# A change to a kernel

A Trainium2 kernel in Tile for eight cores. Each change is traced through the code before it is run; then its result is given, and at the end why.

## The inputs

From the reference program:

~~~python
D_MODEL = 2048
BATCH = 1
SEQ = 512
DEPTH = 1
RG_WIDTH = D_MODEL // 2
RG_BLOCKS = 16
RG_BLOCK_DIM = RG_WIDTH // RG_BLOCKS
RG_CONV = 4
RG_C = 8.0
ATTN_HEADS = 8
ATTN_HEAD_DIM = 64
ATTN_V_DIM = 2 * ATTN_HEAD_DIM
ATTN_QK_WIDTH = ATTN_HEADS * 2 * ATTN_HEAD_DIM
ATTN_WIDTH = ATTN_HEADS * ATTN_V_DIM
MIX_WIDTH = RG_WIDTH + ATTN_WIDTH
IN_WIDTH = 2 * RG_WIDTH + 2 * ATTN_QK_WIDTH + ATTN_WIDTH
IN_SPLITS = (RG_WIDTH, 2 * RG_WIDTH, 2 * RG_WIDTH + ATTN_QK_WIDTH, 2 * RG_WIDTH + 2 * ATTN_QK_WIDTH)
D_FF = 5632
FFN_CONV = 3
Q_BLOCK = 128
DEEPNORM_ALPHA = (2.0 * DEPTH) ** 0.25
DEEPNORM_BETA = (8.0 * DEPTH) ** -0.25
LN_EPS = 1e-5
RMS_EPS = 1e-5
kernel_name = "hymba_rglru_diffattn_alibi_convffn_deepnorm"
_drawn_inputs = setup_float32
def setup_float32(seed: int = 0) -> dict:
    key = jax.random.key(0)
    ks = jax.random.split(key, 24)
    f32 = jnp.float32
    nrm = lambda k, shape, s: jax.random.normal(k, shape, f32) * s
    a0 = jax.random.uniform(ks[9], (DEPTH, RG_WIDTH), f32, minval=0.9, maxval=0.999)
    return {
        "x": jax.random.normal(ks[0], (BATCH, SEQ, D_MODEL), f32),
        "w_in": nrm(ks[1], (DEPTH, D_MODEL, IN_WIDTH), D_MODEL ** -0.5),
        "rg_conv_w": nrm(ks[2], (DEPTH, RG_CONV, RG_WIDTH), RG_CONV ** -0.5),
        "rg_conv_b": nrm(ks[3], (DEPTH, RG_WIDTH), 0.01),
        "rg_gate_a_w": nrm(ks[4], (DEPTH, RG_BLOCKS, RG_BLOCK_DIM, RG_BLOCK_DIM), RG_BLOCK_DIM ** -0.5),
        "rg_gate_a_b": nrm(ks[5], (DEPTH, RG_WIDTH), 0.01),
        "rg_gate_x_w": nrm(ks[6], (DEPTH, RG_BLOCKS, RG_BLOCK_DIM, RG_BLOCK_DIM), RG_BLOCK_DIM ** -0.5),
        "rg_gate_x_b": nrm(ks[7], (DEPTH, RG_WIDTH), 0.01),
        "rg_lambda": jnp.log(a0) - jnp.log1p(-a0),
        "lam_q1": nrm(ks[10], (DEPTH, ATTN_HEAD_DIM), 0.1),
        "lam_k1": nrm(ks[11], (DEPTH, ATTN_HEAD_DIM), 0.1),
        "lam_q2": nrm(ks[12], (DEPTH, ATTN_HEAD_DIM), 0.1),
        "lam_k2": nrm(ks[13], (DEPTH, ATTN_HEAD_DIM), 0.1),
        "subln_g": 1.0 + nrm(ks[14], (DEPTH, ATTN_V_DIM), 0.02),
        "w_out": nrm(ks[15], (DEPTH, MIX_WIDTH, D_MODEL), MIX_WIDTH ** -0.5 * DEEPNORM_BETA),
        "ln_mix_g": 1.0 + nrm(ks[16], (DEPTH, D_MODEL), 0.02),
        "ln_mix_b": nrm(ks[17], (DEPTH, D_MODEL), 0.02),
        "w_up": nrm(ks[18], (DEPTH, D_MODEL, 2 * D_FF), D_MODEL ** -0.5),
        "ffn_conv_w": nrm(ks[19], (DEPTH, FFN_CONV, 2 * D_FF), FFN_CONV ** -0.5),
        "ffn_conv_b": nrm(ks[20], (DEPTH, 2 * D_FF), 0.01),
        "w_down": nrm(ks[21], (DEPTH, D_FF, D_MODEL), D_FF ** -0.5 * DEEPNORM_BETA),
        "ln_ffn_g": 1.0 + nrm(ks[22], (DEPTH, D_MODEL), 0.02),
        "ln_ffn_b": nrm(ks[23], (DEPTH, D_MODEL), 0.02),
    }
def setup_float32(seed=0):
    import zlib
    import numpy as np
    out = dict(_drawn_inputs(seed))
    spreads = {}
    factors = {'rg_conv_b': 23.838,
     'rg_gate_a_b': 200.0,
     'rg_gate_x_b': 187.259,
     'lam_q1': 8.0,
     'subln_g': 8.0,
     'ln_mix_g': 2.768,
     'ln_mix_b': 2.697,
     'ffn_conv_b': 8.0,
     'ln_ffn_g': 22.619,
     'ln_ffn_b': 23.016,
     'rg_gate_a_w': 3.454}
    for name, (base, spread) in spreads.items():
        noise = np.random.default_rng([zlib.crc32(name.encode()), seed]).standard_normal(out[name].shape)
        drawn = base * np.exp(spread * noise) if base else spread * noise
        out[name] = __import__('jax').numpy.asarray(drawn.astype(out[name].dtype))
    for name, factor in factors.items():
        out[name] = (out[name] * factor).astype(out[name].dtype)
    return out
def setup_inputs():
    return {k: jnp.asarray(v).astype(jnp.bfloat16) for k, v in setup_float32(0).items()}
~~~

## The kernel

This version passes the check below.

~~~python
import math
from contextlib import ExitStack
import concourse.bass as bass
from concourse import mybir
ALL = [list(range(8))]
BF = mybir.dt.bfloat16
F32 = mybir.dt.float32
A = mybir.AluOpType
AF = mybir.ActivationFunctionType
AX = mybir.AxisListType
P = 128
S = 512
D = 2048
KT = D // P
RGW = 1024
DFF = 5632
FC = DFF // 8
ALPHA = 2.0 ** 0.25
LAM_INIT = 0.8 - 0.6 * math.exp(0.0)
EPS = 1e-5
ALPHA_HI = 1.1875
def input_shard_spec():
    return {"w_down": (None, ("core_a", "core_b", "hbm"), None)}
class Plan:
    HOP = 0.2
    SLACK = 0.4
    HOLD = 0.2
    PHASE = 8.76
    def __init__(self):
        self.free = dict.fromkeys(("pe", "ve", "sc", "gp"), 0.0)
        self.now = self.end = 0.0
        self.events = {}
        self.table = None
        self.ticks = {}
        self.filler = None
        self.rows = P
        self.chains = []
        self.slots = {"ps": [0.0] * 7, "cvo": [0.0] * 3, "part": [0.0] * 2, "a4": [0.0]}
    def get(self, n=1, pool="ps"):
        slots = self.slots[pool]
        while len(slots) < n:
            yield (pool, n)
        slots.sort()
        for _ in range(n):
            self.now = max(self.now, slots.pop(0))
    def put(self, n=1, pool="ps"):
        self.slots[pool] += [self.end] * n
    def stream(self, cols, share):
        tick = int((max(self.now, self.free["pe"]) + self.PHASE) / 3.413)
        self.ticks[tick] = self.ticks.get(tick, 0) + cols * share
        def busy(t):
            return self.ticks.get(t, 0) >= 3060
        rate = 0.833 if not busy(tick - 1) else 0.513 if busy(tick - 2) else 0.417
        return rate * cols / 1000
    def op(self, eng, cost):
        start = max(self.now, self.free[eng])
        self.free[eng] = start + cost
        self.end = max(self.end, start + cost)
    def add(self, gen, rank=0):
        self.chains.append([gen, rank, self.free["pe"], None])
    def signal(self, name, delay=0.0):
        self.events[name] = max(self.now, self.end) + delay
    def at(self, name, when):
        self.events[name] = when
    def step(self, ch):
        self.now = self.end = ch[2]
        try:
            w = next(ch[0])
        except StopIteration:
            self.chains.remove(ch)
            return
        if w == "go":
            ch[2] = self.free["pe"]
        elif w is not None:
            ch[3] = w
            ch[2] = max(ch[2], self.end)
        else:
            ch[2] = self.end + self.HOP
    def run(self, last):
        while last not in self.events:
            ready = []
            for ch in self.chains:
                if isinstance(ch[3], tuple):
                    pool, n = ch[3]
                    if len(self.slots[pool]) < n:
                        continue
                    ch[2] = max(ch[2], sorted(self.slots[pool])[n - 1] + self.HOP)
                    ch[3] = None
                elif ch[3] is not None:
                    if ch[3] not in self.events:
                        continue
                    ch[2] = max(ch[2], self.events[ch[3]] + self.HOP)
                    ch[3] = None
                ready.append(ch)
            assert ready, f"nothing can run before {last}"
            t = self.free["pe"]
            busy = max(self.free["ve"], self.free["sc"]) - (0.6 if "ag1" in self.events else self.SLACK)
            soon = [ch for ch in ready if ch[1] < 1 and t < ch[2] < t + self.HOLD]
            when = []
            for ch in ready:
                w = max(ch[2], busy) if 1 <= ch[1] < 10 else ch[2]
                if 1 <= ch[1] < 10:
                    w = max([w] + [c[2] + 0.01 for c in soon if c[1] < ch[1]])
                when.append(w)
            can = [ch for ch, w in zip(ready, when) if w <= t]
            if not can:
                while self.filler and self.free["pe"] + 0.35 < min(when):
                    self.now = 0.0
                    self.filler()
                self.free["pe"] = min(when)
                continue
            low = min(ch[1] for ch in can)
            self.step(min((ch for ch in can if ch[1] == low), key=lambda ch: ch[2] if low < 5 else 0))
class Planned:
    TABLES = {"Exp": 0, "Tanh": 0, "Sqrt": 3, "Gelu_apprx_tanh": 11, "Ln": 5}
    def __init__(self, plan, key, eng):
        self.plan, self.key, self.eng, self.prev = plan, key, eng, None
    def __getattr__(self, name):
        fn = getattr(self.eng, name)
        if not callable(fn) or name.startswith("dma"):
            return fn
        def call(*a, **k):
            res = fn(*a, **k)
            out = a[0] if a else k["out"]
            src = a[1] if len(a) > 1 else out
            n = math.prod(out.shape[1:])
            if name == "tensor_reduce":
                n = math.prod(src.shape[1:])
            if self.key == "pe":
                if src.dtype == F32 and name == "matmul":
                    n = 4 * max(n, 64)
                cost = self.plan.stream(max(n, 40), src.shape[0] / P)
                if src.shape[0] != self.plan.rows:
                    cost += 0.1
                    self.plan.rows = src.shape[0]
            elif self.key == "ve":
                cost = 0.07 + 0.00104 * n * (2 if name == "tensor_tensor_scan" else 1)
                if name == "scalar_tensor_tensor" and n > 100:
                    cost += 0.06
                ins_ = [x for x in list(a[1:]) + list(k.values()) if hasattr(x, "tensor")]
                if any(x.tensor.name == self.prev for x in ins_):
                    self.plan.now = max(self.plan.now, self.plan.free["ve"] + 0.12)
                self.prev = out.tensor.name
                if name == "tensor_copy" and src.dtype == BF:
                    cost = 0.07 + 0.00052 * n
                if name == "tensor_tensor" and out.dtype == BF and src.dtype == BF:
                    cost = 0.07 + 0.00052 * n
            elif self.key == "sc":
                cost = 0.13 + 0.0007 * n + (0.1 if k.get("accum_out") is not None else 0)
                cost += 0.05 * (k.get("bias") is not None) + 0.09 * (not isinstance(k.get("scale", 1.0), float))
                tab = self.TABLES.get(getattr(a[2], "name", ""), None) if name == "activation" else None
                if tab is not None and tab != self.plan.table:
                    self.plan.table = tab
                    cost += 1.28
            else:
                cost = 0.05 + 0.00085 * n if name == "memset" else 0.35 + 0.0013 * n if n == 256 else 0.5
            self.plan.op(self.key, cost)
            self.plan.last = res.ins.name
            if self.key == "pe":
                self.plan.lastpe = res.ins.name
            return res
        return call
def kernel(tc, ins, outs):
    nc = tc.nc
    out = outs[0]
    pid = nc.partition_id()
    plan = Plan()
    sy = nc.sync
    ve, sc, gp, pe = (Planned(plan, k, e) for k, e in
                      (("ve", nc.vector), ("sc", nc.scalar), ("gp", nc.gpsimd), ("pe", nc.tensor)))
    with (
        tc.sbuf_pool(name="const", bufs=1) as cp,
        tc.sbuf_pool(name="wts", bufs=1) as wp,
        tc.sbuf_pool(name="acts", bufs=1) as ap,
        tc.sbuf_pool(name="work", bufs=2) as wk,
        tc.sbuf_pool(name="mem", bufs=1) as mp,
        tc.psum_pool(name="psum", bufs=1) as pp,
    ):
        keep = ExitStack()
        keepall = ExitStack()
        E = mybir.EngineType
        keepall.enter_context(tc.manual_schedule(engines={E.PE, E.Activation, E.DVE, E.Pool}))
        W0 = 63520
        places, top = {}, W0
        size = {BF: 2, F32: 4}
        def mt(shape, dt, name, off, bufs=1):
            return mp.tile(list(shape), dt, name=name, offset=off, bufs=bufs)
        def work(name, cols, dt, bufs=1):
            nonlocal top
            if name not in places:
                places[name] = top
                top += cols * size[dt] * bufs
            return mp.tile([P, cols], dt, name=name, offset=places[name], bufs=bufs)
        xrow = [mt([P, D], BF, f"xrow{t}", 4096 * t) for t in range(4)]
        xv = ins["x"][0, :, :].rearrange("(t p) f -> p t f", p=P)
        wi = [mt([P, KT, P], BF, f"wi{b}", 16384 + 4096 * b) for b in range(5)]
        wiv = ins["w_in"][0, :, :].rearrange("(t p) f -> p t f", p=P)
        wo = wp.tile([P, 2, D], BF, name="wo")
        FW = (384, 320)
        wu = [[wp.tile([P, KT, FW[fh]], BF, name=f"wu{fh}{c}") for c in range(2)] for fh in range(2)]
        wuv = ins["w_up"][0, :, :].rearrange("(t p) (c f) -> p t c f", p=P, c=2)
        wdv = ins["w_down"][0, :, :]
        RX, RG, Q, K, V = range(5)
        flight = []
        def behind(dma, depth=3):
            if len(flight) >= depth:
                tc.add_manual_dep(dma.ins, flight[-depth].ins.name,
                                  mybir.DependencyInfo(mybir.DependencyClass.Sync, mybir.DependencyReason.DATA))
            flight.append(dma)
        def load_wi(b):
            behind(sy.dma_start(out=wi[b][:], in_=wiv[:, :, bass.ds(pid * P + b * RGW, P)]))
        for q in range(2):
            behind(sy.dma_start(out=xrow[0][:, 1024 * q:1024 * q + 1024], in_=xv[:, 0, 1024 * q:1024 * q + 1024]))
        for t in range(1, 4):
            behind(sy.dma_start(out=xrow[t][:], in_=xv[:, t, :]))
        load_wi(K)
        load_wi(Q)
        load_wi(RX)
        load_wi(V)
        load_wi(RG)
        xres = ap.tile([P, 4, 256], BF, name="xres")
        for t in range(4):
            sy.dma_start(
                out=xres[:, t, :],
                in_=ins["x"][0, bass.ds(pid * 16 + t * P, 16), :].rearrange("p (g c) -> (p g) c", g=8),
            )
        for j in range(2):
            behind(sy.dma_start(out=wo[:, j, :], in_=ins["w_out"][0, bass.ds(pid * P + j * RGW, P), :]))
        def load_wu(fh, c, dq):
            return sy.dma_start(
                out=wu[fh][c][:, 4 * dq:4 * dq + 4, :],
                in_=wuv[:, 4 * dq:4 * dq + 4, c, bass.ds(pid * FC + 384 * fh, FW[fh])],
            )
        for c in range(2):
            for dq in range(4):
                behind(load_wu(0, c, dq))
        def after(dma, name):
            tc.add_manual_dep(dma.ins, name,
                              mybir.DependencyInfo(mybir.DependencyClass.Sync, mybir.DependencyReason.DATA))
            return dma
        idf = cp.tile([P, P], F32, name="idf")
        idb = cp.tile([P, P], BF, name="idb")
        gp.memset(idf[:], 1.0)
        gp.affine_select(out=idf[:], in_=idf[:], compare_op=A.is_equal, fill=0.0, base=0,
                         pattern=[[-1, P]], channel_multiplier=1)
        gp.tensor_copy(idb[:], idf[:])
        hT = [ap.tile([P, KT, 258], BF, name=f"hT{h}") for h in range(2)]
        hrow = [ap.tile([P, 256], F32, name=f"hrow{t}") for t in range(4)]
        mrv = [ap.tile([P, 8, 256], BF, name=f"mrv{t}") for t in range(4)]
        ve.memset(hT[0][:, :, 0:2], 0.0)
        cc = keep.enter_context(tc.collective(
            replica_groups=ALL, sems=12, shared_outs=[t[:] for t in hT + mrv]))
        sems = iter(cc.sems)
        ident = {}
        for nm, dt, val in (("ahi", BF, ALPHA_HI), ("alo", BF, ALPHA - ALPHA_HI), ("af", F32, ALPHA)):
            ident[nm] = cp.tile([P, P], dt, name=nm)
            ve.tensor_scalar(ident[nm][:], idf[:], val, None, A.mult)
        vrow = cp.tile([9, P], BF, name="vrow")
        frow = cp.tile([4, 11 * P], BF, name="frow")
        gb8 = cp.tile([8, 4, 256], BF, name="gb8")
        lqk = cp.tile([P, 4, 64], BF, name="lqk")
        wst = cp.tile([P, 2, 64], BF, name="wst")
        wab = cp.tile([P, P], BF, name="wab")
        wxb = cp.tile([P, P], BF, name="wxb")
        mine = bass.ds(pid * P, P)
        for i, nm in enumerate(["ln_mix_g", "ln_mix_b", "ln_ffn_g", "ln_ffn_b"]):
            sc.dma_start(out=gb8[:, i, :], in_=ins[nm][0, :].rearrange("(g c) -> g c", g=8))
        gp.dma_start(out=vrow[0:4, :], in_=ins["rg_conv_w"][0, :, mine])
        for i, nm in enumerate(["rg_conv_b", "rg_gate_a_b", "rg_gate_x_b", "rg_lambda"]):
            gp.dma_start(out=vrow[4 + i:5 + i, :], in_=ins[nm][0:1, mine])
        gp.dma_start(out=vrow[8:9, :], in_=ins["subln_g"][0:1, :])
        for i, nm in enumerate(["rg_gate_a_w", "rg_gate_x_w"]):
            gp.dma_start(out=wst[:, i, :],
                         in_=ins[nm][0, bass.ds(pid * 2, 2), :, :].rearrange("a i j -> (a i) j"))
        mneg = cp.tile([P, P], BF, name="mneg")
        gp.memset(mneg[:], 0.0)
        gp.affine_select(out=mneg[:], in_=mneg[:], compare_op=A.is_ge, fill=-1e30, base=0,
                         pattern=[[-1, P]], channel_multiplier=1)
        bones = cp.tile([P, P], F32, name="bones")
        sel = cp.tile([8, P], BF, name="sel")
        gp.tensor_copy(sel[:].rearrange("g (a b) -> g a b", b=8),
                       idf[0:8, 0:8].unsqueeze(1).to_broadcast([8, 16, 8]))
        sel16 = cp.tile([16, P], BF, name="sel16")
        gp.tensor_copy(sel16[:].rearrange("p (a b) -> p a b", b=8),
                       idf[0:16, 0:16].unsqueeze(2).to_broadcast([16, 16, 8]))
        perm = cp.tile([P, P], BF, name="perm")
        gp.tensor_copy(perm[:].rearrange("k (p g) -> k p g", g=8), idf[:].rearrange("k (g p) -> k p g", g=8))
        kp = mt([P, S], F32, "kp", 53248)
        al = cp.tile([P, S], BF, name="al")
        on64 = cp.tile([P, P], BF, name="on64")
        gp.memset(kp[:], 0.0)
        for r in (0, 64):
            gp.iota(kp[r:r + 1, :], pattern=[[P, 4], [0, P]], base=0, channel_multiplier=0,
                    allow_small_or_imprecise_dtypes=True)
            gp.iota(kp[r + 32:r + 33, :], pattern=[[0, 4], [1, P]], base=0, channel_multiplier=0,
                    allow_small_or_imprecise_dtypes=True)
        gp.memset(on64[:], 1.0)
        slt = cp.tile([P, 8], F32, name="slt")
        for h in range(8):
            ve.memset(slt[:, h:h + 1], 2.0 ** -(h + 1))
        slope = cp.tile([P, 1], F32, name="slope")
        ve.tensor_copy(slope[:], slt[:, bass.ds(pid, 1)])
        for i, nm in enumerate(["lam_q1", "lam_k1", "lam_q2", "lam_k2"]):
            sc.dma_start(out=lqk[:, i, :], in_=ins[nm][0:1, :].to_broadcast([P, 64]))
        cw = ins["ffn_conv_w"][0, :, :].rearrange("k (c f) -> k c f", c=2)
        cb = ins["ffn_conv_b"][0:1, :].rearrange("k (c f) -> k c f", c=2)
        for r, n, src in ((0, 3, cw), (3, 1, cb)):
            sc.dma_start(out=frow[r:r + n, 0:1280].rearrange("k (c f) -> k c f", c=2),
                         in_=src[:, :, bass.ds(pid * FC, 640)])
            sc.dma_start(out=frow[r:r + n, 1280:1408].rearrange("k (c f) -> k c f", c=2),
                         in_=src[:, :, bass.ds(pid * FC + 640, 64)])
        ve.memset(wab[:], 0.0)
        ve.memset(wxb[:], 0.0)
        mhalf = cp.tile([P, 1], F32, name="mhalf")
        ve.memset(mhalf[:], -0.5)
        zeps = cp.tile([P, 2], F32, name="zeps")
        ve.memset(zeps[:, 0:1], 0.0)
        ve.memset(zeps[:, 1:2], EPS)
        tiny = cp.tile([P, 1], F32, name="tiny")
        ve.memset(tiny[:], 1e-30)
        xT = [mt([P, KT, 256], BF, f"xT{h}", 36864 + 8192 * h) for h in range(2)]
        qT = mt([P, S], BF, "qT", 55296)
        kT = mt([P, S], BF, "kT", 56320)
        vv = mt([P, 4, P], BF, "vv", 57344)
        rgx = mt([P, S + 4], BF, "rgx", 58368)
        hst = mt([P, S], F32, "hst", 59424)
        mixT = mt([P, 2, S], BF, "mixT", 61472)
        ve.memset(rgx[:, 0:4], 0.0)
        def psum(shape, dt=F32):
            return pp.tile(list(shape), dt, name="ps", tag="ps", bufs=7)
        warm = pp.tile([P, P], F32, name="warm")
        def filler():
            pe.matmul(warm[:], idb[:], idb[:], start=True, stop=True)
        nlam = None
        def columns():
            pv = psum([P, 9], BF)
            pe.transpose(pv[:], vrow[:], idb[0:9, 0:9])
            vcol = cp.tile([P, 9], F32, name="vcol")
            ve.tensor_copy(vcol[:], pv[:])
            for i, w in enumerate((wab, wxb)):
                for j in range(2):
                    ve.tensor_copy(w[64 * j:64 * j + 64, 64 * j:64 * j + 64], wst[64 * j:64 * j + 64, i, :])
            ve.tensor_scalar(al[:], kp[:], slope[:], None, A.mult)
            dg = cp.tile([P, 4, P], BF, name="dg")
            for k in range(4):
                ve.tensor_scalar(dg[:, k, :], idb[:], vcol[:, k:k + 1], None, A.mult)
            t = cp.tile([P, 6], F32, name="lst")
            lam = vcol[:, 7:8]
            sc.activation(t[:, 0:1], lam, AF.Abs)
            sc.activation(t[:, 1:2], t[:, 0:1], AF.Exp, scale=-1.0)
            sc.activation(t[:, 2:3], t[:, 1:2], AF.Ln, bias=1.0)
            ve.tensor_scalar(t[:, 3:4], lam, 0.0, 4.0, A.min, A.mult)
            ls = cp.tile([P, 3], F32, name="ls")
            ve.scalar_tensor_tensor(ls[:, 0:1], t[:, 2:3], -4.0, t[:, 3:4], A.mult, A.add)
            ve.tensor_scalar(ls[:, 1:2], ls[:, 0:1], -1.0, None, A.mult)
            ve.tensor_scalar(ls[:, 2:3], ls[:, 0:1], 2.0, None, A.mult)
            sg = cp.tile([P, 1], F32, name="sg")
            ve.tensor_scalar(sg[:], vcol[:, 8:9], 1.0 - LAM_INIT, None, A.mult)
            hb2 = cp.tile([P, 2], F32, name="hb2")
            ve.tensor_scalar(hb2[:], vcol[:, 5:7], 0.5, None, A.mult)
            return vcol, dg, ls, sg, hb2
        def lam_chain():
            nonlocal nlam
            yield "lam"
            pr = cp.tile([P, 2, 64], F32, name="lpr")
            l4 = lqk[:].rearrange("p (a b) d -> p a b d", b=2)
            ve.tensor_tensor(pr[:], l4[:, :, 0, :], l4[:, :, 1, :], A.mult)
            lsum = cp.tile([P, 2], F32, name="lsum")
            ve.tensor_reduce(lsum[:], pr[:], axis=AX.X, op=A.add)
            yield
            le = cp.tile([P, 2], F32, name="le")
            sc.activation(le[:], lsum[:], AF.Exp)
            yield
            nlam = cp.tile([P, 1], F32, name="nlam")
            ve.tensor_tensor(nlam[:], le[:, 1:2], le[:, 0:1], A.subtract)
            ve.tensor_scalar(nlam[:], nlam[:], LAM_INIT, None, A.subtract)
            plan.signal("nlam")
        def conv_columns():
            pf = psum([P, 44], BF)
            for t in range(11):
                pe.transpose(pf[:, 4 * t:4 * t + 4], frow[:, P * t:P * t + P], idb[0:4, 0:4])
            fcol = cp.tile([P, 44], F32, name="fcol")
            ve.tensor_copy(fcol[:], pf[:])
            return fcol
        def ln_vectors():
            pb = psum([P, P])
            pe.matmul(pb[:], sel16[:], sel16[:], start=True, stop=True)
            ve.tensor_scalar(bones[:], pb[:], 1.0 / D, None, A.mult)
            gb = cp.tile([P, 4, 256], F32, name="gb")
            for i in range(2):
                pg = psum([P, 512])
                pe.matmul(pg[:], sel[:], gb8[:, 2 * i:2 * i + 2, :], start=True, stop=True)
                sc.copy(gb[:, 2 * i:2 * i + 2, :], pg[:])
            return gb
        def transpose_x(t):
            for hh in range(2):
                yield f"x{t}" if t else "x0" + "ab"[hh]
                yield from plan.get()
                pt = psum([P, 8, P], BF)
                for j in range(8):
                    pe.transpose(pt[:, j, :], xrow[t][:, (8 * hh + j) * P:(8 * hh + j + 1) * P], idb[:])
                dst = xT[t // 2][:, 8 * hh:8 * hh + 8, t % 2 * P:t % 2 * P + P]
                if True:
                    ve.tensor_copy(dst, pt[:])
                else:
                    sc.copy(dst, pt[:])
                plan.put()
                yield "go"
            plan.signal(f"xT{t}")
        def proj(b, half):
            yield f"wi{b}"
            yield f"xT{2 * half + 1}"
            yield from plan.get()
            ps = psum([P, 256])
            for kt in range(KT):
                pe.matmul(ps[:], wi[b][:, kt, :], xT[half][:, kt, :],
                          start=(kt == 0), stop=(kt == KT - 1))
                if kt % 2 and kt < KT - 1:
                    yield "go"
            return ps
        def proj_v(half):
            yield f"wi{V}"
            yield f"xT{2 * half + 1}"
            yield from plan.get()
            ps = psum([P, 2, P])
            for i in range(2):
                for kt in range(KT):
                    t = 2 * half + i
                    pe.matmul(ps[:, i, :], xT[half][:, kt, i * P:i * P + P], wi[V][:, kt, :],
                              start=(kt == 0), stop=(kt == KT - 1))
                    if kt % 4 == 3:
                        yield "go"
            yield
            sc.copy(vv[:, 2 * half:2 * half + 2, :], ps[:])
            plan.put()
            plan.signal(f"v{half}")
        def proj_k(half):
            ps = yield from proj(K, half)
            yield
            ve.tensor_copy(kT[:, 256 * half:256 * half + 256], ps[:])
            plan.put()
            plan.signal(f"k{half}")
        def proj_q(half):
            ps = yield from proj(Q, half)
            yield
            sc.activation(qT[:, 256 * half:256 * half + 256], ps[:], AF.Copy, scale=0.125)
            plan.put()
            plan.signal(f"q{half}")
            yield
        def proj_rx(half):
            s0 = 256 * half
            ps = yield from proj(RX, half)
            yield
            sc.copy(rgx[:, 4 + s0:4 + s0 + 256], ps[:])
            plan.put()
            plan.signal(f"rx{half}")
            yield
        def proj_gate(half):
            ps = yield from proj(RG, half)
            yield
            g = work("g", 256, F32)
            ve.tensor_copy(g[:], ps[:])
            plan.put()
            gates[half] = g
            plan.signal(f"rg{half}")
            yield
        def rg_chain(half):
            s0 = 256 * half
            yield "cols"
            yield f"rx{half}"
            yield from plan.get()
            pc = psum([P, 256])
            for k in range(4):
                pe.matmul(pc[:], dg[:, k, :], rgx[:, 1 + k + s0:1 + k + s0 + 256],
                          start=(k == 0), stop=(k == 3))
            yield
            u = work("u", 256, BF)
            sc.activation(u[:], pc[:], AF.Identity, bias=vcol[:, 4:5])
            plan.put()
            yield
            yield from plan.get()
            pr = psum([P, 512])
            pe.matmul(pr[:, 0:256], wab[:], u[:], start=True, stop=True)
            pe.matmul(pr[:, 256:512], wxb[:], u[:], start=True, stop=True)
            yield
            th = work("th", 256, F32)
            ig = work("ig", 256, F32)
            sc.activation(th[:], pr[:, 0:256], AF.Tanh, bias=hb2[:, 0:1], scale=0.5)
            sc.activation(ig[:], pr[:, 256:512], AF.Tanh, bias=hb2[:, 1:2], scale=0.5)
            plan.put()
            yield
            iu = work("iu", 256, F32)
            ve.scalar_tensor_tensor(iu[:], ig[:], 1.0, u[:], A.add, A.mult)
            tl = work("tl", 256, F32)
            a = work("a", 256, F32)
            e2 = work("e2", 256, F32)
            sc.activation(tl[:], th[:], AF.Tanh, scale=ls[:, 1:2], bias=ls[:, 1:2])
            sc.activation(e2[:], th[:], AF.Exp, scale=ls[:, 2:3], bias=ls[:, 2:3])
            yield
            ve.scalar_tensor_tensor(e2[:], e2[:], 1.0, tl[:], A.add, A.mult)
            sc.activation(a[:], th[:], AF.Exp, scale=ls[:, 0:1], bias=ls[:, 0:1])
            yield
            yield f"tanh{half}"
            sc.activation(e2[:], e2[:], AF.Sqrt, scale=0.25, bias=tiny[:])
            yield
            ve.tensor_tensor(e2[:], e2[:], iu[:], A.mult)
            init = 0.0 if half == 0 else hst[:, s0 - 1:s0]
            ve.tensor_tensor_scan(hst[:, s0:s0 + 256], a[:], e2[:], init, A.mult, A.add)
            yield
            yield (f"gate{half}")
            ve.scalar_tensor_tensor(mixT[:, 0, s0:s0 + 256], hst[:, s0:s0 + 256], 0.5, ggs[half][:], A.mult, A.mult)
            plan.signal(f"lru{half}")
        def gate_chain(half):
            yield (f"rg{half}")
            g = gates[half]
            x2 = work("x2", 256, F32)
            c = math.sqrt(2.0 / math.pi)
            sc.activation(x2[:], g[:], AF.Square)
            yield
            ve.scalar_tensor_tensor(x2[:], x2[:], 1.0 / 0.044715, g[:], A.add, A.mult)
            yield
            sc.activation(x2[:], x2[:], AF.Tanh, scale=c * 0.044715)
            plan.signal(f"tanh{half}", -plan.HOP)
            yield
            gg = work("gg", 256, F32)
            ve.scalar_tensor_tensor(gg[:], x2[:], 1.0, g[:], A.add, A.mult)
            ggs[half] = gg
            plan.signal(f"gate{half}")
        def attn(i):
            W = (i + 1) * P
            q0 = i * P
            half = i // 2
            yield "cols"
            yield f"q{half}"
            yield f"k{half}"
            if i % 2:
                yield f"soft{i - 1}"
            pss, pbuf, sm = [], [], []
            yield from plan.get(2)
            pss = [psum([P, 512]) for c in range(2)]
            rows = [slice(64 * c, 64 * c + 64) for c in range(2)]
            for c in range(2):
                pe.matmul(pss[c][:, 0:W], qT[rows[c], q0:q0 + P], kT[rows[c], 0:W], start=True, stop=False)
            yield "go"
            for c in range(2):
                pe.matmul(pss[c][:, 0:W], on64[rows[c], :], al[rows[c], 0:W], start=False, stop=False)
            yield "go"
            for c in range(2):
                pe.matmul(pss[c][:, q0:W], idb[:], mneg[:], start=False, stop=True)
            yield
            for c in range(2):
                ps = pss[c]
                mx = wk.tile([P, 1], F32, name=f"mx{c}")
                ve.tensor_reduce(mx[:], ps[:, 0:W], axis=AX.X, op=A.max, negate=True)
                yield
                pb = work(f"pb{c}", 512, F32, 2)
                s = wk.tile([P, 1], F32, name=f"sm{c}")
                sc.activation(pb[:, 0:W], ps[:, 0:W], AF.Exp, bias=mx[:], accum_out=s[:])
                pbuf.append(pb)
                sm.append(s)
                if c == 0:
                    plan.end = plan.free["ve"] - plan.HOP
                yield
            plan.signal(f"soft{i}")
            plan.put(2)
            yield "nlam"
            rr = wk.tile([P, 3], F32, name="rr")
            ve.reciprocal(rr[:, 0:1], sm[0][:])
            ve.reciprocal(rr[:, 1:2], sm[1][:])
            ve.scalar_tensor_tensor(rr[:, 2:3], rr[:, 1:2], sm[0][:], nlam[:], A.mult, A.mult)
            wb = work("wb", 512, BF, 2)
            ve.scalar_tensor_tensor(wb[:, 0:W], pbuf[1][:, 0:W], rr[:, 2:3], pbuf[0][:, 0:W], A.mult, A.add)
            yield
            yield from plan.get()
            pt = psum([P, 4, P], BF)
            for kb in range(i + 1):
                pe.transpose(pt[:, kb, :], wb[:, kb * P:kb * P + P], idb[:])
            yield
            wT = work("wT", 4 * P, BF, 2)[:].rearrange("p (a b) -> p a b", a=4)
            ve.tensor_copy(wT[:, 0:i + 1, :], pt[:, 0:i + 1, :])
            plan.put()
            yield
            yield f"v{half}"
            yield from plan.get()
            po = psum([P, P])
            for kb in range(i + 1):
                pe.matmul(po[:], wT[:, kb, :], vv[:, kb, :], start=(kb == 0), stop=(kb == i))
            yield
            sq = work("sq", P, F32)
            ss = wk.tile([P, 2], F32, name="ss")
            sc.activation(sq[:], po[:], AF.Square, scale=rr[:, 0:1], accum_out=ss[:, 0:1])
            yield
            ve.tensor_scalar(ss[:, 0:1], ss[:, 0:1], 1.0 / P, EPS, A.mult, A.add)
            yield
            gp.tensor_tensor(ss[:, 1:2], ss[:, 0:1], mhalf[:], A.pow)
            yield
            ob = work("ob", P, BF, 2)
            ve.tensor_scalar(ob[:], po[:], rr[:, 0:1], ss[:, 1:2], A.mult, A.mult)
            plan.put()
            yield
            yield from plan.get()
            pq = psum([P, P], BF)
            pe.transpose(pq[:], ob[:], idb[:])
            yield
            ve.tensor_scalar(mixT[:, 1, q0:q0 + P], pq[:], sg[:], None, A.mult)
            plan.put()
            plan.signal(f"attn{i}")
        def evict(dst, src, i):
            if i % 2 == 0:
                sc.copy(dst, src)
            else:
                ve.tensor_copy(dst, src)
        def out_proj(t):
            yield (f"lru{t // 2}")
            yield (f"attn{t}")
            yield "wo"
            yield from plan.get(1, "part")
            yield "go"
            pb = wk.tile([P, D], BF, name="part", tag="part", bufs=2)
            for j in range(4):
                yield from plan.get()
                ps = psum([P, 512])
                for k in range(2):
                    pe.matmul(ps[:], mixT[:, k, t * P:t * P + P], wo[:, k, 512 * j:512 * j + 512],
                              start=(k == 0), stop=(k == 1))
                yield "go"
                plan.now = plan.free["pe"]
                evict(pb[:, 512 * j:512 * j + 512], ps[:], j)
                plan.put()
            last = plan.last
            yield
            scatter_rows(mrv[t], pb)
            plan.put(1, "part")
            if t == 1:
                for dq in range(4):
                    behind(load_wu(1, 0, dq) if dq else after(load_wu(1, 0, dq), last), 2)
            plan.signal(f"sent{t}")
            plan.signal(f"out{t}", 2.4)
        def send(dst, src, **how):
            sem = next(sems)
            inc = cc.remote_dma_broadcast_einops(dst, src, remote_sem=sem, **how)
            cc.wait_inc(sem, inc, acquire=[dst])
        def scatter_rows(dst, pb):
            send(dst[:], pb[:], rearrange="R (S p) (g c) -> S (p g) R c", sizes=dict(p=16, g=8))
        def fold_pe(ps, rv, how):
            for r in range(8):
                pe.matmul(ps[:], how[:], rv[:, r, :], start=False, stop=(r == 7))
        def fold_dve(rv):
            a4 = mt([P, 4, 256], F32, "a4", 40960)
            ve.tensor_tensor(a4[:], rv[:, 0:4, :], rv[:, 4:8, :], A.add)
            ve.tensor_tensor(a4[:, 0:2, :], a4[:, 0:2, :], a4[:, 2:4, :], A.add)
            ve.tensor_tensor(a4[:, 0, :], a4[:, 0, :], a4[:, 1, :], A.add)
            return a4[:, 0, :]
        def layernorm(ps, res, sm, gi, dst):
            y = wk.tile([P, 256], F32, name="y")
            st = [wk.tile([P, 1], F32, name=f"st{i}") for i in range(2)]
            ysq = wk.tile([P, 256], F32, name="ysq")
            yield from plan.get()
            pm = psum([P, 2])
            pe.matmul(pm[:], idf[:], zeps[:], start=True, stop=False)
            if ps is not None:
                ve.tensor_scalar(y[:], ps[:], 1.0, 0.0, A.mult, A.add, accum_out=st[0][:])
                yield
                sc.activation(ysq[:], ps[:], AF.Square, accum_out=st[1][:])
                plan.put()
            else:
                ve.scalar_tensor_tensor(y[:], res, ALPHA, sm, A.mult, A.add, accum_out=st[0][:])
                plan.put(1, "a4")
                yield
                sc.activation(ysq[:], y[:], AF.Square, accum_out=st[1][:])
                yield
            pe.matmul(pm[:, 0:1], bones[:], st[0][:], start=False, stop=False)
            if ps is not None:
                yield
            pe.matmul(pm[:, 1:2], bones[:], st[1][:], start=False, stop=True)
            mv = wk.tile([P, 4], F32, name="mv")
            ve.tensor_copy(mv[:, 0:1], pm[:, 0:1])
            yield
            ve.scalar_tensor_tensor(mv[:, 2:3], mv[:, 0:1], mv[:, 0:1], pm[:, 1:2], A.mult, A.subtract,
                                    reverse1=True)
            plan.put()
            yield
            gp.tensor_tensor(mv[:, 3:4], mv[:, 2:3], mhalf[:], A.pow)
            ve.scalar_tensor_tensor(y[:], y[:], mv[:, 0:1], gb[:, gi, :], A.subtract, A.mult)
            yield
            ve.scalar_tensor_tensor(dst, y[:], mv[:, 3:4], gb[:, gi + 1, :], A.mult, A.add)
            yield
        def mix_norm(t):
            yield "gb"
            if t < 2:
                yield f"sent{t}"
                yield from plan.get()
                ps = psum([P, 256])
                for nm in ("ahi", "alo"):
                    pe.matmul(ps[:], ident[nm][:], xres[:, t, :], start=(nm == "ahi"), stop=False)
                yield f"out{t}"
                fold_pe(ps, mrv[t], idb)
                yield
                yield from layernorm(ps, None, None, 0, hrow[t][:])
            else:
                yield f"out{t}"
                yield from plan.get(1, "a4")
                fold = fold_dve(mrv[t])
                yield
                yield from layernorm(None, xres[:, t, :], fold, 0, hrow[t][:])
            yield from plan.get()
            pt = psum([P, 2, P])
            for j in range(2):
                pe.transpose(pt[:, j, :], hrow[t][:, j * P:j * P + P], idf[:])
            yield
            hb = wk.tile([P, KT, 16], BF, name="hb")
            ve.tensor_copy(hb[:].rearrange("d (g j) p -> d j p g", j=2),
                           pt[:].rearrange("d j (p g) -> d j p g", g=8))
            plan.put()
            if t == 1:
                for dq in range(4):
                    behind(load_wu(1, 1, dq) if dq else after(load_wu(1, 1, dq), plan.last), 2)
            c0 = 2 + t % 2 * P
            for q in range(2):
                send(hT[t // 2][:, 8 * q:8 * q + 8, c0:c0 + P].rearrange("d t (r s) -> d t r s", r=8),
                     hb[:, 8 * q:8 * q + 8, :], repeat="R d t s -> S d t R s")
            plan.signal(f"ag{t}", 2.4)
        def conv(ps, col, dst, tmp_dt=F32):
            t = mt([P, 256], F32, "cv", 10240, 3)
            sc.activation(t[:], ps[:, 2:258], AF.Identity, bias=col[3], scale=col[2])
            ve.scalar_tensor_tensor(t[:], ps[:, 1:257], col[1], t[:], A.mult, A.add)
            ve.scalar_tensor_tensor(dst, ps[:, 0:256], col[0], t[:], A.mult, A.add)
        def fcols(c, t):
            q = 4 * (10 if t == 5 else 5 * c + t)
            return [fcol[:, q + k:q + k + 1] for k in range(4)]
        def up(t, half, n):
            if half == 1 or n < 3:
                yield from plan.get(1, "cvo")
            place = 13312 + 1024 * (n % 3) if half == 1 or n < 3 else 45056 + 1024 * (n - 3)
            o = []
            for c in range(2 if t < 5 else 1):
                yield from plan.get()
                ps = psum([P, 258])
                for kt in range(KT):
                    lhs = wu[t // 3][c][:, kt, t % 3 * P:t % 3 * P + P] if t < 5 else \
                        wu5[:, kt, :, :].rearrange("p c f -> p (c f)")
                    pe.matmul(ps[:], lhs, hT[half][:, kt, :], start=(kt == 0), stop=(kt == KT - 1))
                    if kt % 2:
                        yield "go"
                plan.now = plan.free["pe"]
                o.append(mt([P, 256], BF, f"cvo{c}_{place}", place + 512 * c))
                conv(ps, fcols(c, t), o[c][:])
                plan.put()
                yield "go"
            plan.add(post(t, half, o, n), 1 if half == 0 else 0)
        def post(t, half, o, n):
            if half == 0:
                yield "attn3"
                yield "lru1"
            else:
                yield
            gt = wk.tile([P, 256], BF, name="gt")
            sl = slice(256 * half, 256 * half + 256)
            r = P if t < 5 else 64
            sc.activation(gt[0:r, :], o[0][0:r, :], AF.Gelu_apprx_tanh)
            yield
            if t < 5:
                ve.tensor_tensor(act[:, t, sl], gt[:], o[1][:], A.mult)
            else:
                for r in range(2):
                    ve.tensor_tensor(act5[64 * r:64 * r + 64, sl], gt[0:64, :], o[0][64:128, :], A.mult)
            if half == 1 or n < 3:
                plan.put(1, "cvo")
            plan.signal(f"act{half}{t}")
        def down(t):
            yield from plan.get(1, "part")
            pb = wk.tile([P, D], BF, name="part", tag="part", bufs=2)
            sl = slice(t * P, t * P + P)
            def part(j, ks):
                cs = slice(512 * j, 512 * j + 512)
                for n, k in enumerate(ks):
                    pe.matmul(pss[j][:], act[:, k, sl], wd[:, k, cs], start=False, stop=(k == 4))
                    if n % 2 or k == 4:
                        yield "go"
                if ks[-1] == 4:
                    plan.now = plan.free["pe"]
                    evict(pb[:, cs], pss[j][:], 0 if t == 3 else j)
                    plan.put()
                    if t == 3 and j:
                        b, g = ((0, 4), (4, 2), (6, 2))[j - 1]
                        send(frv[t][16 * b:16 * b + 16 * g], pb[:, 256 * b:256 * b + 256 * g],
                             rearrange="R (S p) (g c) -> S (g p) R c", sizes=dict(p=16, g=g))
                        plan.signal(f"sent3{j}")
            h = t // 2
            yield f"act{h}5"
            yield from plan.get(4)
            pss = [psum([P, 512]) for j in range(4)]
            for j in range(4):
                rows = slice(64 * (j % 2), 64 * (j % 2) + 64)
                pe.matmul(pss[j][:], act5[rows, sl], wd5[rows, 512 * j:512 * j + 512], start=True, stop=False)
            yield "go"
            for k in range(3):
                yield f"act{h}{k}"
            yield from part(0, (0, 1, 2))
            yield from part(1, (0, 1, 2))
            for k in (3, 4):
                yield f"act{h}{k}"
            for j, ks in ((0, (3, 4)), (1, (3, 4)), (2, (0, 1, 2, 3, 4)), (3, (0, 1, 2, 3, 4))):
                yield from part(j, ks)
            yield "late"
            plan.now = max(plan.free["ve"], plan.free["sc"])
            if t < 3:
                scatter_rows(frv[t], pb)
            plan.put(1, "part")
            plan.signal(f"down{t}", 2.4 if t < 3 else 1.7)
        def final_norm(t):
            ob = wk.tile([P, 256], BF, name="fo")
            if t == 3:
                yield "sent32"
                yield from plan.get()
                ps = psum([P, 256])
                pe.matmul(ps[:], ident["af"][:], hrow[t][:], start=True, stop=False)
                yield f"down{t}"
                fold_pe(ps, frv[t], perm)
                yield
                yield from layernorm(ps, None, None, 2, ob[:])
            else:
                yield f"down{t}"
                yield from plan.get(1, "a4")
                fold = fold_dve(frv[t])
                yield
                yield from layernorm(None, hrow[t][:], fold, 2, ob[:])
            n = 4 if t == 3 else 2
            for h in range(n):
                rows = slice(P // n * h, P // n * h + P // n)
                send(fin[t][rows], ob[rows], repeat="R q c -> S q R c")
                sy.dma_start(
                    out=out[0, t * P:t * P + P, :].rearrange("(r h p) (g c) -> h (p g) r c", r=8, h=n, g=8)[h],
                    in_=fin[t][rows])
            plan.signal(f"fin{t}")
        gates, ggs = {}, {}
        for ev, when in (("x0a", 2.9), ("x0b", 3.6), ("x1", 5.4), ("x2", 7.0), ("x3", 8.6),
                         ("wi3", 11.9), ("wi2", 14.9), ("wi0", 17.8), ("wi4", 20.7), ("wi1", 23.6), ("wo", 27.5),
                         ("vecs", 9.7), ("lam", 10.0), ("gb8", 10.0), ("frow", 15.2)):
            plan.at(ev, when)
        for key in plan.free:
            plan.free[key] = 0.0
        vcol, dg, ls, sg, hb2 = [None] * 5
        def setup():
            nonlocal vcol, dg, ls, sg, hb2
            yield "vecs"
            yield from plan.get()
            vcol, dg, ls, sg, hb2 = columns()
            plan.put()
            plan.signal("cols")
        def setup2():
            nonlocal gb, fcol
            yield "gb8"
            yield from plan.get(3)
            gb = ln_vectors()
            plan.put(3)
            plan.signal("gb")
            yield "frow"
            yield from plan.get()
            fcol = conv_columns()
            plan.put()
            yield "go"
        gb = fcol = None
        mains = [transpose_x(0), transpose_x(1), proj_k(0), transpose_x(2), transpose_x(3), proj_q(0),
                 proj_rx(0), proj_v(0), proj_gate(0), proj_k(1), proj_q(1), proj_rx(1), proj_v(1),
                 proj_gate(1)]
        for i, g in enumerate(mains):
            plan.add(g, 10 + i)
        plan.add(setup(), 5)
        plan.add(lam_chain())
        plan.add(setup2(), 9)
        for half in range(2):
            r = 2 * half
            plan.add(rg_chain(half), r)
            plan.add(gate_chain(half), r)
            plan.add(attn(2 * half), r)
            plan.add(attn(2 * half + 1), r)
            for t in (2 * half, 2 * half + 1):
                plan.add(out_proj(t), 0.5 * half + 0.1 * (t % 2))
                plan.add(mix_norm(t), 0.5 * half)
        wd = wd5 = act = act5 = wu5 = None
        def late_loads(last):
            nonlocal wd
            yield "rg1"
            yield "v1"
            yield "ag1"
            wd = mt([P, 5, D], BF, "wd", 16384)
            for k in range(6):
                d = sy.dma_start(out=wd[:, k, :], in_=wdv[P * k:P * k + P, :]) if k < 5 else None
                if k < 2:
                    after(d, last)
                if d is not None:
                    behind(d, 2)
                    continue
                for r in range(2):
                    v = [w.rearrange("p (a b c) -> p a b c", b=2, c=512)[:, :, r, :] for w in
                         (wd5[64 * r:64 * r + 64, :], wdv[640:704, :])]
                    behind(sy.dma_start(out=v[0], in_=v[1]), 2)
            for q in range(4):
                for c in range(2):
                    gp.tensor_copy(wu5[:, 4 * q:4 * q + 4, c, :], wu[1][c][:, 4 * q:4 * q + 4, 256:320])
                    yield
        def blanks():
            nonlocal act, act5, wu5, wd5
            yield "rg0"
            act = mt([P, 5, S], BF, "act", 4096)
            act5 = mt([P, S], BF, "act5", 9216)
            wu5 = mt([P, KT, 2, 64], BF, "wu5", 0)
            wd5 = mt([P, D], BF, "wd5", 36864)
        def ups(half):
            yield f"ag{2 * half + 1}"
            for n, t in enumerate((0, 1, 2, 5, 3, 4)):
                if half == 0 and n == 1:
                    ve.tensor_copy(hT[1][:, :, 0:2], hT[0][:, :, 256:258])
                    plan.add(late_loads(plan.lastpe), 0)
                yield from up(t, half, n)
            plan.signal(f"up{half}")
        plan.add(blanks(), 1)
        plan.add(ups(0), 20)
        plan.op("pe", 1.7)
        plan.filler = filler
        def rest():
            yield "up0"
            yield from down(0)
            yield from down(1)
            yield from ups(1)
            yield from down(2)
            yield from down(3)
        plan.add(rest(), 20)
        plan.run("ag3")
        keep.close()
        frv = [mt([P, 8, 256], BF, f"frv{t}", off) for t, off in enumerate((45056, 49152, 53248, 57344))]
        fin = [mt([P, 8, 256], BF, f"fin{t}", W0 + 4096 * t) for t in range(4)]
        late = ExitStack()
        cc = late.enter_context(tc.collective(
            replica_groups=ALL, sems=16, shared_outs=[t[:] for t in frv + fin]))
        sems = iter(cc.sems)
        plan.at("late", 0.0)
        for t in range(4):
            plan.add(final_norm(t))
        plan.run("fin3")
        late.close()
        keepall.close()
~~~

## The check

Each version is built for the chip and then run in the instruction-level simulator with its race detector on. The run must end, and the outputs must be finite and agree with the reference within bounds. A version can fail by a data race, a semaphore race, a deadlock, NaN or inf, wrong values, a read of memory that it has not written, or a refusal by the build. The simulator fills memory that was never written with NaN and refuses most reads of bytes that still belong to an earlier tile. Tile gives a tile its slot at its first write; tiles of one tag take their slots in the order in which the code first writes them, while other ready work may be reordered; a deadlock over slots is found when the kernel is built.

## Change 1, to the kernel above

~~~diff
--- before.py
+++ after.py
@@ -94,7 +94,7 @@
                 ready.append(ch)
             assert ready, f"nothing can run before {last}"
             t = self.free["pe"]
-            busy = max(self.free["ve"], self.free["sc"]) - (0.6 if "ag1" in self.events else self.SLACK)
+            busy = max(self.free["ve"], self.free["sc"]) - (2.0 if "ag1" in self.events else self.SLACK)
             soon = [ch for ch in ready if ch[1] < 1 and t < ch[2] < t + self.HOLD]
             when = []
             for ch in ready:
~~~

### Trace

1. The diff has one hunk. In `Plan.run`, the slack subtracted in `busy` once "ag1" is in `self.events` goes from 0.6 to 2.0. No tile, bank, semaphore, tag, shape or index is edited. What can move is the order in which chains are stepped, which under `tc.manual_schedule` is the issue order on PE, Activation, DVE and Pool.

2. Which chains use `busy`? `w = max(ch[2], busy) if 1 <= ch[1] < 10 else ch[2]`. After "ag1" this concerns `rg_chain(1)`, `gate_chain(1)`, `attn(2)` and `attn(3)` at rank 2, if unfinished, and the half-0 `post` chains at rank 1. `setup` (5) and `setup2` (9) precede "ag1", because `mix_norm` waits for "gb" and attention for "cols". `blanks` waits for "rg0", also earlier. Norms, `out_proj` and half-1 posts have rank below 1, and `ups` and `rest` rank 20; they shift only indirectly.

3. Can half-0 and half-1 users of a one-buffer `work` tile (`g`, `u`, `gg`, `e2`) now cross? "ag1" needs "out1", hence "lru0" and "attn1". `lru0` is signalled after the read of `ggs[0]`. The new value acts only once the half-0 RG-LRU readers and attn(1) have been issued; nothing in half 0 is left to cross.

4. Can `attn(2)` and `attn(3)` overrun? `pb0`, `pb1`, `wb`, `wT` and `ob` have two buffers, as have `rr`, `ss`, `mx` and `sm`. With two blocks, each holds one. `sq` has one, but only its writes exist, both on ScalarE. This closes by count.

5. PSUM: does earlier stepping oversubscribe tag "ps"? Each user runs `plan.get()` before `psum(...)` and `plan.put()` after issuing its last reader. `run` skips a chain when `len(self.slots[pool]) < n`. The seven slots are therefore counted in issue order whatever `busy` says, and a new tile waits only for readers already issued.

6. The `cvo` regions: `up` takes a slot for n = 0, 1, 2 and `post` returns it after the multiply. For n = 3, 4, 5 the addresses are 45056, 46080 and 47104, each used once in half 0. No reuse can precede its reader.

7. `gt` is uncounted: `wk.tile([P, 256], BF, name="gt")` has two buffers, and a yield separates the Gelu from its DVE multiply. Could three Gelus be issued before the first multiply? Suppose three posts were pending at time t with ScalarE free. Gelu 0 costs 0.13 + 0.18 + 1.28 = 1.59, so its multiply is due at t + 1.79. With slack 2.0, `busy` is t − 0.41, then t − 0.10 after the second Gelu, so a third is issued. It would wait for multiply 0. An intervening `conv` would put a DVE instruction, dependent on a later ScalarE instruction, ahead of multiply 0: a cycle.

8. Step 7 needs three pending posts. Under 0.6 the same three posts would be stepped near t, t + 0.99 and t + 1.30, still before t + 1.79. The slack is thus not what prevents it; the number pending decides.

9. How many pend? A post is added after each `up`: 32 matmuls of 258 columns at about 0.108 µs, near 3.4 µs. It waits for "attn3" and "lru1". `wi` loads are planned done by 23.6, so half-1 work fills PE while out_proj(0), out_proj(1), two 2.4 µs transfers and a layernorm lead to "ag1". It should largely finish before the first `up` does. Then each post meets set events alone, and its multiply follows roughly 1.8 µs after the Gelu is issued, or sooner without a table load, within one `up`. If some attention remains, more slack lets it step earlier, which shortens the backlog. The full planned clock is not summed here, so this is a likelihood.

10. Does an early Gelu read `o` before it is written? The post is added after the `conv` calls of its `up` are issued, and Tile adds the semaphore waits. The write to `act` over `xrow` likewise follows issued readers. Remote sends take semaphores with `next(sems)` in issue order: 4 scatters and 8 gathers still make 12.

11. Weighing: the edit is a scheduling constant. The riskiest access is a third `gt` write before the first multiply. The spacing of about 3.4 µs between posts most likely closes it, with a deadlock as the alternative. A pass is forecast.

Verdict before the run: it passes the check (chance of passing: 84 in 100).

### Result

The version passed the check.

## Why change 1 passed

A near version deadlocked:

~~~text
concourse.bass_interp.DeadlockException: Deadlock detected!
Tile cvo1_47104_1395 (needed by I-1399, InstTensorScalarPtr from kernel.py::123) is waiting for a slot of tag 'offset=47616 bytes=512 bufs=1 align_bytes=32' of pool 'mem' (bufs=1); live tiles on the bytes of that tag's free slots: frv0_1381.
If tiles on the same bytes must be live at the same time, give one of them other bytes, for example with offset= or a larger ring window.
Core 0, ins I-1411, InstTensorTensor from kernel.py::123 deadlocked waiting for instruction I-1399, InstTensorScalarPtr from kernel.py::123 to complete in instruction I-1411
[cut]
~~~

From that version to this one:

~~~diff
--- before.py
+++ after.py
@@ -95,5 +95,5 @@
             assert ready, f"nothing can run before {last}"
             t = self.free["pe"]
-            busy = max(self.free["ve"], self.free["sc"]) - (1.2 if "ag1" in self.events else self.SLACK)
+            busy = max(self.free["ve"], self.free["sc"]) - (2.0 if "ag1" in self.events else self.SLACK)
             soon = [ch for ch in ready if ch[1] < 1 and t < ch[2] < t + self.HOLD]
             when = []
~~~

The weakest place is not `gt` but bytes used by two phases. `up` puts the last three half-0 outputs at `45056 + 1024 * (n - 3)`, so n = 5 has `cvo1` at 47104 + 512 = 47616. After `plan.run("ag3")`, `frv` places `frv0` at 45056: 8 × 256 × 2 = 4096 bytes, up to 49152, covering all of them. The planner lets mix_norm(3) signal "ag3" without waiting for `ups(0)`; nothing in `run` requires "up0" first.

The near version shows the bad order. Tile `cvo1_47104_1395` waits for the bytes at 47616 while `frv0_1381` is live. The lower id and the code place of `frv` indicate that "ag3" came before that last half-0 output was written. The blocked InstTensorTensor, I-1411, is likely the multiply in `post`.

The only differing line is `busy`: 1.2 there, 2.0 here. That slack decides when ranks 1 to 9 are stepped, and so whether the half-0 convolutions are issued before "ag3". With 0.6 and 2.0 the order comes out right; with 1.2 it does not. The protection is the planned clock, not a dependency. Why the middle value loses is not pinned by the message. The rule comes from the code and the message: one set of bytes holds one live tile.

On a chip. No chip run of this version is shown, and a pass in the simulator leaves that open.

The trace in hindsight. The pass was reached by a wrong cause: step 9 decided it from `gt` spacing, and no step examined `frv0`.

Step 6: "No reuse can precede its reader" is false in general. `frv0` covers 45056 to 49152, and in the near version it is live before `cvo1_47104` is written.

Step 9: "after each `up`: 32 matmuls" is false for t = 5, where one pass of `c` gives 16, near 1.7 µs.

Step 3: "nothing in half 0 is left to cross" is too strong: "ag1" needs "attn1", which needs only "soft0" of `attn(0)`. The two-block count of step 4 leans on the same claim and is not proved either.

Step 2: that `setup2` must precede "ag1" is not established. "gb" is signalled before `conv_columns()`, which waits for "frow"; only the planned clock puts that last part ahead of "ag1".

Step 9 also rested on an unsummed clock. The result settles that no `gt` cycle arises at 2.0.

To carry over. When a scheduling constant changes in a kernel with hand-set offsets, list the tiles of different phases that share bytes, and check whether an event or only the planned clock keeps the earlier tile's first write ahead of the later tile's.
